# A change to a kernel

A Trainium2 kernel in raw Bass. Each change is traced through the code before it is run; then its result is given, and at the end why.

## The inputs

From the reference program:

~~~python
D_MODEL = 1024
BATCH = 1
SEQ = 512
DEPTH = 1
CHUNK = 64
BAND_CHUNKS = 9
ATTN_HEADS = 8
HEAD_DIM = 64
ATTN_WIDTH = ATTN_HEADS * HEAD_DIM
POOL_WINDOWS = (2, 4, 8, 16)
POOL_GROUPS = len(POOL_WINDOWS)
POOL_WIDTH = D_MODEL // 2
POOL_GROUP_DIM = POOL_WIDTH // POOL_GROUPS
MAX_REL_DIST = 256
N_REL = 2 * MAX_REL_DIST + 1
D_FF = 2816
CONV_WIDTH = 3
N_BRANCH = 2
IN_WIDTH = 3 * ATTN_WIDTH + POOL_WIDTH + N_BRANCH * D_MODEL
EPS = 1e-6
D_MIX = D_MODEL
D_PLE = 256
DA = D_MIX // 2
HA = 4
DA_V = DA // HA
DA_QK = DA_V // 2
DB = D_MIX - DA
HB = 16
DB_H = DB // HB
D_IN = 3 * DA + 3 * DB
GRID_W = 64
WIN_R = 8
WIN_C = 16
Q_COLS = 16
K_COLS = 32
ROPE_THETA = 10000.0
Q_BLOCK = 128
NEG = -1e30
N_GROUPS = 4
EXPERTS_PER_GROUP = 8
N_EXPERTS = N_GROUPS * EXPERTS_PER_GROUP
TOP_K = 2
D_EXPERT = 512
MOE_BLOCK = 128
_drawn_inputs = setup_inputs
def setup_inputs(seed=0):
    out = dict(first_inputs(seed))
    for name, value in second_inputs(seed + 1).items():
        if name != "x":
            out[name + "_2"] = value
    return out
def setup_inputs(seed=0):
    import zlib
    import numpy as np
    out = dict(_drawn_inputs(seed))
    spreads = {}
    factors = {'b_gate': 7.363,
     'rel_bias': 3.162,
     'conv_b': 3.314,
     'g_mix_2': 3.873,
     'g_qa_2': 4.955,
     'g_ka_2': 4.646,
     'lam_q1_2': 3.019,
     'g_sub_2': 5.012,
     'g_qb_2': 8.0,
     'g_kb_2': 8.0,
     'rpb_2': 5.716,
     'g_ffn_2': 3.219,
     'g_plg_2': 32.985,
     'g_ple_2': 35.725}
    for name, (base, spread) in spreads.items():
        noise = np.random.default_rng([zlib.crc32(name.encode()), seed]).standard_normal(out[name].shape)
        drawn = base * np.exp(spread * noise) if base else spread * noise
        out[name] = __import__('jax').numpy.asarray(drawn.astype(out[name].dtype))
    for name, factor in factors.items():
        out[name] = (out[name] * factor).astype(out[name].dtype)
    return out
~~~

## The kernel

This version passes the check below. Parts that the changes do not touch are left out, as marked.

~~~python
from collections import deque
from contextlib import ExitStack
import numpy as np
import concourse.bass as bass
from concourse import mybir
F32 = mybir.dt.float32
F32R = mybir.dt.float32r
I32 = mybir.dt.int32
ACT = mybir.ActivationFunctionType
ALU = mybir.AluOpType
AX = mybir.AxisListType.X
NTOK, D = 512, 1024
TT, KD = 4, 8
UNIT = 2048
NS = 4
NSPLIT = 3
# ... lines 17 to 19 left out
R0 = HT0 + 8192
# ... lines 21 to 29 left out
LAM0 = 0.8 - 0.6 * float(np.exp(0.0))
KB = [0, 8, 24, 32]
# ... lines 32 to 54 left out
def ffn_order():
    steps = [([0, 1, 2], [0, 1])]
    for n in range(1, 5):
# ... lines 58 to 64 stand in the diff
        keys += [("ap", i), ("ga", i), ("gb", i)]
    keys += [("wo", i) for i in range(4)]
# ... lines 67 to 82 left out
def stagger(count, steps, gap=3):
    for n in range(gap * (count - 1) + steps):
        for t in range(count):
            if 0 <= n - gap * t < steps:
                yield t, n - gap * t
class Psum:
    def __init__(self):
        self.filled, self.emptied, self.at, self.turn = [0] * 8, [0] * 8, {}, 0
    def put(self, key, banks=range(8), counted=True):
        b = banks[self.turn % len(banks)]
        self.turn += 1
        self.at[key] = (b, self.filled[b], self.emptied[b])
        self.filled[b] += counted
        self.emptied[b] += 1
class Steps:
    def __init__(self, sem):
        self.sem, self.n = sem, 0
    def mark(self, ins):
        ins.then_inc(self.sem, 1)
        self.n += 1
def build(nc, x_d, wd, w1_d, w3_d, w2_d, cols_d, rows_d, cst_d, wr_d, wpg_d, pT_d, tb_d, nb_d, out_d):
    with ExitStack() as ctx:
        def sb(name, shape, dt=F32):
            return ctx.enter_context(nc.sbuf_tensor(name, shape, dt))
        def sem(name):
            return ctx.enter_context(nc.semaphore(name))
        X = sb("X", [128, TT, D])
        cols = sb("cols", [128, NCOLS])
        rows = sb("rows", [128, NROWS])
        rowb = sb("rowb", [128, D])
# ... lines 113 to 120 left out
        def overlay(name, o, *shape, dt=F32R):
            with ExitStack() as s:
                if o:
                    s.enter_context(nc.sbuf_tensor(name + "_before", [128, o], F32))
                return s.enter_context(nc.sbuf_tensor(name, [128, *shape], dt))
# ... lines 126 to 131 stand in the diff
        ST = [overlay(f"ST{i}", A0 + 10240 + 512 * i, NTOK) for i in range(6)]
        YH, YL = ([overlay(f"{n}{i}", A0 + 13312 + o + 2048 * i, D) for i in range(3)] for n, o in (("YH", 0), ("YL", 1024)))
        PH, PL = ([overlay(f"{n}{i}", A0 + 14336 + o + 4096 * i, UNIT) for i in range(2)]
# ... lines 135 to 140 left out
        def col(name, i=0, n=1):
            o = COLS[name][0]
            return cols[:, o + i:o + i + n]
# ... lines 144 to 149 left out
        ident = con("ident")
        iota = con("iota")
        def mem(o, *shape):
            n = int(np.prod(shape))
            assert o + n <= M_SZ, (o, shape)
            v = M[:, o:o + n]
            if len(shape) == 2:
                v = v.rearrange("p (a b) -> p a b", a=shape[0])
            if len(shape) == 3:
                v = v.rearrange("p (a b c) -> p a b c", a=shape[0], b=shape[1])
            return v
        def region(o, *shape):
            return mem(R0 + o, *shape)
# ... lines 163 to 165 left out
        def stat(n=1):
            a = st[:, o_st[0]:o_st[0] + n]
            o_st[0] += n
            assert o_st[0] <= 1760
            return a
# ... lines 171 to 175 left out
        d_cst, d_cols, d_wpg, d_rows, d_rowb, d_wr, d_pT, d_tb, d_tb2 = (
            sem(n) for n in ("d_cst", "d_cols", "d_wpg", "d_rows", "d_rowb", "d_wr", "d_pT", "d_tb", "d_tb2"))
        d_nb = [sem(f"d_nb{i}") for i in range(2)]
        d_out = [sem(f"d_out{i}") for i in range(3)]
        act_own, dve_own, pool_own = (Steps(sem(n)) for n in ("act_own", "dve_own", "pool_own"))
        n_sqrt, n_scaled, n_hi, n_keep_hi, n_keep_lo = (
            sem(n) for n in ("n_sqrt", "n_scaled", "n_hi", "n_keep_hi", "n_keep_lo"))
# ... lines 183 to 185 left out
        a_neg, a_exp, a_norm, a_pv, ya_hi = (sem(n) for n in ("a_neg", "a_exp", "a_norm", "a_pv", "ya_hi"))
# ... lines 187 to 193 stand in the diff
        o_sq, o_ms, o_sqrt, o_norm, o_hi = (sem(n) for n in ("o_sq", "o_ms", "o_sqrt", "o_norm", "o_hi"))
# ... lines 195 to 199 left out
        ps = Psum()
        six = range(6)
# ... lines 202 to 257 left out
        WOVEN = [(("h", 2 + n // 4, n % 4), j) for n in range(8) for j in range(2)] + [(("vb", f), j) for f in range(4) for j in range(2)]
        woven_by = [min(len(WOVEN), (3 * i + 4) // 2) for i in range(len(DIF) + 3)]
# ... lines 260 to 267 stand in the diff
                ps.put(("ds", i, 1), range(4))
# ... lines 269 to 273 left out
            if i in TURN_AT:
                for t in range(TT):
# ... lines 276 to 292 stand in the diff
                ps.put(("no", (i - 3) // 4), [6 + (i - 3) // 4 % 2], counted=False)
            if 2 <= i <= len(NBR) + 1:
# ... lines 295 to 304 left out
        for key in ("rlt", "rk"):
# ... lines 306 to 360 left out
        def claim(e, key):
            b, _, emptied = ps.at[key]
            if emptied:
                e.wait_ge(out_of[b], emptied)
            return bank[b], full[b]
        def filled(e, key):
            b, n, _ = ps.at[key]
            e.wait_ge(full[b], n + 1)
            return bank[b], out_of[b]
        def held(key):
            b = ps.at[key][0]
            return bank[b], out_of[b]
        def fills_of(key):
            return full[ps.at[key][0]]
        def taken(e, key):
            b, _, n = ps.at[key]
            e.wait_ge(out_of[b], n + 1)
        keys, NDENSE = unit_order()
        unit = {key: n for n, key in enumerate(keys)}
# ... lines 380 to 389 left out
        slot_of, slot_round, slot_after, last_in = {}, {}, {}, {}
        for n in range(NDENSE):
            b = n % NS if n < TWO else (n - TWO) % 2
# ... lines 393 to 400 stand in the diff
                n = to_place.popleft()
                slot_of[n], slot_after[n] = open_slots.popleft()
                slot_round[n] = rounds[slot_of[n]]
# ... lines 404 to 435 left out
        for g, (_, u) in enumerate(QK):
# ... lines 437 to 441 left out
        for key in [("in", 4), ("wo", 0), ("in2", 0), ("in2", 2), ("in2", 4)]:
# ... lines 443 to 459 left out
        def unit_read(e, key):
            by = read_by[key]
            if isinstance(by, int):
                e.wait_ge(w_used, by)
            else:
                b, n, _ = ps.at[by]
# ... lines 466 to 472 stand in the diff
        def split_bufs(n):
            if n < NDENSE:
                return w_hi[SPLIT_BUF[n]], w_lo[SPLIT_BUF[n]]
            return PH[plg_split[n] % 2], PL[plg_split[n] % 2]
        def split_act(e, n):
            hi, _ = split_bufs(n)
            unit_ready(e, n)
            e.activation(hi[:, :], slots[slot_of[n]], ACT.Copy).then_inc(split_hi_done, 1)
        def split_dve(e, n):
            hi, lo = split_bufs(n)
            e.wait_ge(split_hi_done, split_index(n) + 1)
            e.tensor_tensor(lo[:, :], slots[slot_of[n]], hi[:, :], ALU.subtract).then_inc(split_lo_done, 1)
        def next_split_act(e, key):
            unit_read(e, key)
            split_act(e, unit[key] + NSPLIT)
        def next_split_dve(e, key):
            split_dve(e, unit[key] + NSPLIT)
        def split_ready(e, key):
            e.wait_ge(split_lo_done, split_index(unit[key]) + 1)
        def parts(key, k):
            hi, lo = split_bufs(unit[key])
            return (v[:, :].rearrange("p (k n) -> p k n", k=k) for v in (hi, lo))
# ... lines 495 to 501 stand in the diff
        NORM_N = (0, 4, 8, None, 12)
        NORM_ST = [[[stat(), stat(), stat()] for _ in range(TT)] for _ in range(5)]
        eps = con("eps")
        def norm_xs(R, t):
            return NORM_XS[R][t % len(NORM_XS[R])]
        def ht_place(t, h):
            return slice(None), slice(4 * h, 4 * h + 4), slice(t * 128, (t + 1) * 128)
        def load_gain(e, R):
            o = BIG[GAIN_OF[R]]
            e.dma_start(GAIN[R][:, :], rows_d[:, o:o + D].to_broadcast([128, D])).then_inc(d_gain, 16)
        def norm_act(e, R, t, s):
            ss, sq, r = NORM_ST[R][t]
            if s == 0:
# ... lines 515 to 517 left out
                if R in (1, 2):
                    e.wait_ge(xadd, 4 * (R - 1) + t + 1)
# ... lines 520 to 524 left out
                e.activation(sq, ss, ACT.Sqrt, scale=1.0 / D, bias=eps).then_inc(n_sqrt, 1)
            if s == 3 and R != 3:
                for h in range(2):
                    b, _ = filled(e, ("n", R, t, h))
                    e.activation(HTH[ht_place(t, h)], b[:, :].rearrange("p (k n) -> p k n", k=4), ACT.Copy).then_inc(n_hi, 1)
# ... lines 530 to 546 stand in the diff
                                       op1=ALU.mult).then_inc(n_scaled, 1)
            if s == 4 and R != 3:
                for h in range(2):
                    b, empties = held(("n", R, t, h))
                    e.wait_ge(n_hi, 2 * (NORM_N[R] + t) + h + 1)
                    e.tensor_tensor(HTL[ht_place(t, h)], b[:, :].rearrange("p (k n) -> p k n", k=4), HTH[ht_place(t, h)],
                                    ALU.subtract).then_inc(empties, 1)
# ... lines 554 to 563 stand in the diff
                b, fills = claim(e, ("n", R, t, h))
                for k in range(4):
                    at = (4 * h + k) * 128
                    m = e.transpose(b[:, k * 128:(k + 1) * 128], norm_xs(R, t)[:, at:at + 128], ident)
                m.then_inc(fills, 1)
# ... lines 569 to 591 left out
        def res_dve(e, Q, t, s):
# ... lines 593 to 601 left out
            if s == 0 and Q == 1:
                for h in range(2):
                    at = slice(h * 512, (h + 1) * 512)
# ... lines 605 to 624 left out
        def gemm3_T(e, key, n0, out, fills, hi, lo, k0=0):
# ... lines 626 to 631 left out
        ht = [[v[:, k, :] for k in range(KD)] for v in (HTH, HTL)]
# ... lines 633 to 661 left out
        def evac_act(e, dst, key, scale=None):
            b, empties = filled(e, key)
            e.activation(dst, b[:, :], ACT.Copy, **({} if scale is None else {"scale": scale})).then_inc(empties, 1)
        def evac_dve(e, dst, key, scale=None):
            b, empties = filled(e, key)
            if scale is None:
                e.tensor_copy(dst, b[:, :]).then_inc(empties, 1)
            else:
                e.tensor_scalar(dst, b[:, :], scale, None, ALU.mult).then_inc(empties, 1)
        def load_dense(e, n):
            if slot_after[n] is not None:
                e.wait_ge(split_lo_done, slot_after[n] + 1)
            e.dma_start(slots[slot_of[n]], source(keys[n])).then_inc(w_ready[slot_of[n]], 16)
# ... lines 675 to 681 left out
        def load_row(e, name):
            o = BIG[name]
            e.dma_start(rowb[:, :], rows_d[:, o:o + D].to_broadcast([128, D])).then_inc(d_rowb, 16)
# ... lines 685 to 1137 left out
        QN = [region(10240 + 512 * i, 512) for i in range(5)]
        QB = [region(12288 + 512 * i, 512) for i in range(3)] + [rowb[:, 512 * i:512 * i + 512] for i in range(2)]
        T1 = [region(6144 + 512 * i, 512) for i in range(2)]
        T2 = [region(7168 + 512 * i, 512) for i in range(2)]
        QK_ST = [[stat(8) for _ in range(3)] for x in range(8)]
        QB_ST = [[stat(64) for _ in range(3)] for G in (2, 3)]
        ROPE = [rowb[:, 512 * i:512 * i + 512].rearrange("p (i t d) -> p i t d", i=2, t=TT) for i in range(2)]
        SPL = [SPLIT0 + 2 * UNIT * i for i in range(3)]
        vbJ, Vj = mem(SPL[0], 4, 4, 256), mem(SPL[1], 8, 512)
# ... lines 1147 to 1248 left out
        def qk_scale_dve(e, x):
            G, t = x // 4, x % 4
            ss, sq, r = QK_ST[x]
# ... lines 1252 to 1291 left out
        def qb_place(G, t):
# ... lines 1293 to 1307 stand in the diff
                e.wait_ge(h_rope, 8)
                for x in range(8):
                    filled(e, ("ht", x // 4, x % 4))
            if n >= 5:
                filled(e, ("ht", 2 + (n - 5) // 4, (n - 5) % 4))
# ... lines 1313 to 1318 stand in the diff
            e.wait_ge(h_sq, 9 + n)
            ss = QB_ST[G - 2][0]
            e.tensor_reduce(ss[:, 16 * t:16 * t + 16], SQ[0].rearrange("p (h d) -> p h d", h=16), AX, ALU.add).then_inc(h_ms, 1)
        def qb_root_act(e, G):
            ss, sq, r = QB_ST[G - 2]
            e.wait_ge(h_ms, 4 * G + 4)
            e.activation(sq, ss, ACT.Sqrt, scale=1.0 / 32, bias=eps).then_inc(h_sqrt, 1)
        def qb_scale_dve(e, G):
            ss, sq, r = QB_ST[G - 2]
            e.wait_ge(h_sqrt, 8 + G - 1)
            dve_own.mark(e.reciprocal(r, sq))
            e.wait_ge(dve_own.sem, dve_own.n)
            for t in range(TT):
                taken(e, ("h", G, t))
                q3 = qb_place(G, t).rearrange("p (h d) -> p h d", h=16)
                e.tensor_tensor(q3, q3, r[:, 16 * t:16 * t + 16].unsqueeze(2).to_broadcast([128, 16, 32]), ALU.mult).then_inc(h_qn, 1)
        OR = region(10240, 4, 512)
# ... lines 1336 to 1338 left out
        QM = [region(2048 * i, 4, 512) for i in range(2)]
        NB = [mem(SPL[2], 4, 3, 256), mem(2 * UNIT, 4, 3, 256)]
        lam = stat(6)
# ... lines 1342 to 1347 stand in the diff
            unit_read(e, ("in2", 11))
            load_nb(e, 0)
        def spread(e, hg):
            for hh in range(4):
                src = qbT[32 * hh:32 * hh + 32, hg, :].rearrange("p (r j c) -> p j r c", j=4, c=16)
                dst = QM[hg % 2][32 * hh:32 * hh + 32, hh, :].rearrange("p (j r c) -> p j r c", j=4, c=16)
                e.tensor_copy(dst, src).then_inc(q_spread, 1)
            e.wait_ge(q_spread, 4 * hg + 4)
# ... lines 1356 to 1364 left out
        def dif_pe(e):
            for i in range(len(DIF) + 3):
# ... lines 1367 to 1388 left out
                if i >= 3:
# ... lines 1390 to 1393 left out
                    if qt == 0:
                        claim(e, ("do", h))
                    taken(e, ("dt", i - 3))
                    for k in range(4):
# ... lines 1398 to 1416 stand in the diff
                        e.wait_ge(d_mx, 2 * i + s + 1)
# ... lines 1418 to 1421 left out
                        b, empties = held(("ds", i, s))
                        e.activation(E[i % 3], b[:, :], ACT.Exp, bias=nm[:, s:s + 1], accum_out=rs[:, s:s + 1]).then_inc(empties, 1)
                if 2 <= i <= len(DIF) + 1:
# ... lines 1425 to 1437 stand in the diff
                if i >= 3 and DIF[i - 3][1] == 3:
                    h = DIF[i - 3][0]
# ... lines 1440 to 1450 stand in the diff
                                       lam[:, i:i + 1]).then_inc(lam_dot, 1)
            e.wait_ge(lam_exp, 1)
# ... lines 1453 to 1458 stand in the diff
                    for s in range(2):
                        b, _ = filled(e, ("ds", i, s))
                        e.tensor_reduce(nm[:, s:s + 1], b[:, :], AX, ALU.max, negate=True).then_inc(d_mx, 1)
                if 1 <= i <= len(DIF):
# ... lines 1463 to 1470 left out
                    dve_own.mark(e.tensor_scalar(E2[j % 3], E2[j % 3], rr[:, 2:3], None, ALU.mult))
# ... lines 1472 to 1485 stand in the diff
                    b, empties = held(("do", h))
                    e.tensor_copy(OR[:, :, h * 128:(h + 1) * 128],
# ... lines 1488 to 1500 stand in the diff
        catR = [v[:, :, :].rearrange("p f (r c) -> p f r c", c=64) for v in (HTH, HTL)]
# ... lines 1502 to 1537 stand in the diff
                        for f in range(4):
                            taken(e, ("oa", f))
                    b, fills = claim(e, ("o2a", t, h))
                    split_ready(e, ("out2", 2 * h))
                    gemm3_rows(e, ("out2", 2 * h), 0, t, b).then_inc(fills, 1)
                if i >= 3:
                    hg, j = NBR[i - 3]
# ... lines 1545 to 1558 left out
                if 2 <= i <= len(NBR) + 1:
                    e.wait_ge(n_norm, i - 1)
                    for half in range(2):
                        b, fills = claim(e, ("nt", i - 2, half))
                        for g in range(4):
# ... lines 1564 to 1569 stand in the diff
            if i >= 3:
# ... lines 1571 to 1574 left out
        def nbr_act(e):
            taken(e, ("do", 3))
# ... lines 1577 to 1599 stand in the diff
                    for jj in range(4):
                        b, _ = held(("no", hg))
                        e.activation(catR[0][:, 4 + hg, :, 16 * jj:16 * jj + 16],
                                     b[:, jj * 128:(jj + 1) * 128].rearrange("p (r c) -> p r c", c=16),
                                     ACT.Copy).then_inc(no_hi, 1)
# ... lines 1605 to 1612 left out
        def nbr_score_dve(e, i):
            hg, j = NBR[i]
            mx, nm, rs, rr = NBR_ST[i]
            jt = (0, 1, 1, 2)[j]
            e.wait_ge(d_nb[hg % 2], 16 * (hg // 2 + 1))
# ... lines 1618 to 1625 left out
            for hp in range(2):
# ... lines 1627 to 1648 stand in the diff
                    e.wait_ge(n_exp, 4 * i)
# ... lines 1650 to 1666 stand in the diff
                    hg = NBR[i - 3][0]
                    e.wait_ge(no_hi, 4 * hg + 4)
# ... lines 1669 to 1674 left out
        def out2_pe(e):
            for hg in range(4):
                taken(e, ("no", hg))
            for t in range(TT):
                for h in range(2):
                    split_ready(e, ("out2", 2 * h + 1))
                    b, fills = claim(e, ("o2", t, h))
# ... lines 1682 to 1694 stand in the diff
            e.tensor_tensor(dst, b[:, :], dst, ALU.add).then_inc(empties, 1)
        def out2_dve(e):
# ... lines 1697 to 1703 stand in the diff
                norm_dve(e, 3, t, s)
        def out2_pool(e):
# ... lines 1706 to 1713 stand in the diff
                if before == "nbr":
                    taken(e, ("ns", len(NBR) - 1, 1))
                    e.wait_ge(n_exp, 4 * len(NBR))
                    e.wait_ge(n_pv, len(NBR))
# ... lines 1718 to 1749 left out
        def route_logits_pe(e, t):
            if t == 0:
                e.wait_ge(d_wr, 16)
            b, fills = claim(e, ("rl", t))
            for h in range(2):
                taken(e, ("n", 3, t, h))
            for k in range(KD):
                m = e.matmul(b[0:36, 0:128], wr[:, k, :], XNT[:, k, t * 128:(t + 1) * 128], start=(k == 0), stop=(k == KD - 1))
            m.then_inc(fills, 1)
# ... lines 1759 to 1868 left out
        PL_ST = [[stat(2), stat(), stat(), stat(), stat()] for _ in range(TT)]
# ... lines 1870 to 1964 left out
        def moe_act(e):
            for what, i, *half in MOE:
# ... lines 1967 to 1989 left out
                if what == "ple":
                    for t in range(TT):
                        ss2, ss, ms, sq, r = PL_ST[t]
# ... lines 1993 to 1998 left out
        def moe_dve(e):
            for what, i, *half in MOE:
# ... lines 2001 to 2030 left out
                if what == "second":
                    for h in range(2):
                        b, empties = held(("y2", i, h))
                        at = slice(None), slice(h * 512, (h + 1) * 512)
# ... lines 2035 to 2037 left out
                if what == "scatter":
                    for t in (2 * half[0], 2 * half[0] + 1):
                        for h in range(2):
                            dst = X[:, t, h * 512:(h + 1) * 512]
# ... lines 2042 to 2049 left out
        def ple_dve(e, t):
            ss2, ss, ms, sq, r = PL_ST[t]
# ... lines 2052 to 2054 left out
            e.tensor_scalar(ms, ss, 1.0 / D, EPS, ALU.mult, ALU.add).then_inc(pl_ms, 1)
# ... lines 2056 to 2058 left out
            for h in range(2):
                b, empties = held(("pl", t, h))
# ... lines 2061 to 2068 stand in the diff
                    if i == 0:
                        e.wait_ge(rt_w32, 1)
# ... lines 2071 to 2224 left out
        sem(n) for n in ("o_init", "o_load", "o_own", "o_sel", "o_gath", "o_xe", "o_hid", "o_silu", "o_hd", "o_turn", "o_hT",
                         "o_second", "o_y", "o_scat", "o_add"))
# ... lines 2227 to 2234 left out
        for w, src in zip((wA, wB, wC), w_d):
# ... lines 2236 to 2242 left out
        for src, dst in ((RK, rc), (W32, wc)):
# ... lines 2244 to 2410 left out
def kernel(**inputs):
# ... lines 2412 to 2415 left out
    for name, a in _layout({k: np.asarray(v) for k, v in inputs.items()}).items():
        a = np.ascontiguousarray(a)
        arrays[f"in_{name}"] = a
        args.append(nc.dram_tensor(f"in_{name}", a.shape, mybir.dt.from_np(a.dtype), kind="ExternalInput").ap())
# ... lines 2420 to 2423 left out
~~~

## The check

Each version is built for the chip and then run in the instruction-level simulator with its race detector on. The run must end, and the outputs must be finite and agree with the reference within bounds. A version can fail by a data race, a semaphore race, a deadlock, NaN or inf, wrong values, a read of memory that it has not written, or a refusal by the build. The simulator fills memory that was never written with NaN and refuses most reads of bytes that still belong to an earlier tile.

## Change 1, to the kernel above

~~~diff
--- before.py
+++ after.py
@@ -58,7 +58,7 @@
         steps.append(([2 * n + 1, 2 * n + 2], [2 * n, 2 * n + 1] if n < 4 else [8]))
     steps.append(([], [9, 10]))
     return steps
-OUT2 = (0, 2, 3, 1)
+OUT2 = (0, 2, 1, 3)
 def unit_order():
     keys = [("in", i) for i in range(8)]
     for i in range(4):
@@ -126,6 +126,8 @@
         HTH, HTL = overlay("HTH", HT0, KD, NTOK), overlay("HTL", HT0 + 4096, KD, NTOK)
         w_hi = [overlay(f"w_hi{i}", SPLIT0 + 2 * UNIT * i, UNIT) for i in range(NSPLIT)]
         w_lo = [overlay(f"w_lo{i}", SPLIT0 + 2 * UNIT * i + UNIT, UNIT) for i in range(NSPLIT)]
+        w_hi.append(overlay("w_hi3", R0, UNIT))
+        w_lo.append(overlay("w_lo3", R0 + 6144, UNIT))
         AH, AL = overlay("AH", R0, NATILE, NTOK), overlay("AL", R0 + NATILE * NTOK, NATILE, NTOK)
         XSH, XSL = overlay("XSH", A0, TT, D), overlay("XSL", A0 + 4096, TT, D)
         S = overlay("S", A0 + 8192, TT, 4 * C)
@@ -187,7 +189,7 @@
         mixed, mt_hi, mt_lo = sem("mixed"), sem("mt_hi"), sem("mt_lo")
         f_c1, f_gelu, f_prod, f_hi, f_lo = (sem(n) for n in ("f_c1", "f_gelu", "f_prod", "f_hi", "f_lo"))
         h_sq, h_ms, h_sqrt, h_rope, h_qn = (sem(n) for n in ("h_sq", "h_ms", "h_sqrt", "h_rope", "h_qn"))
-        gq_done, lam_dot, lam_exp = sem("gq_done"), sem("lam_dot"), sem("lam_exp")
+        gq_done, gs_done, lam_dot, lam_exp = sem("gq_done"), sem("gs_done"), sem("lam_dot"), sem("lam_exp")
         d_mx, d_w, d_pv = sem("d_mx"), sem("d_w"), sem("d_pv")
         q_spread, n_neg, n_exp, n_norm, n_pv, no_hi = (
             sem(n) for n in ("q_spread", "n_neg", "n_exp", "n_norm", "n_pv", "no_hi"))
@@ -260,8 +262,9 @@
         WOVEN_AT = [WOVEN[woven_by[i - 1] if i else 0:woven_by[i]] for i in range(len(DIF) + 3)]
         DONE_AT = [[key for key, j in at if j] for at in WOVEN_AT]
         done_in = {key: i for i, at in enumerate(DONE_AT) for key in at}
-        TURN_AT = {done_in["h", G, 3] + 2: G for G in (2, 3)}
-        VJ_AT = {16: range(0, 3), 17: range(3, 6), 18: range(6, 8)}
+        ROOT_AT, TURN_AT = {5: 2, 13: 3}, {6: 2, 16: 3}
+        SPLIT_AT = {5: 6, 8: 7, 11: 8}
+        OA_EARLY, NBR_FROM = {17: 0, 18: 1}, 17
         for i in range(len(DIF) + 3):
             if i < len(DIF):
                 ps.put(("ds", i, 0), range(4))
@@ -276,17 +279,23 @@
                     ps.put(("ht", TURN_AT[i], t), range(4))
             if i >= 3 and (i - 3) % 4 == 0:
                 ps.put(("do", (i - 3) // 4), [6 + (i - 3) // 4 % 2], counted=False)
-            for v in VJ_AT.get(i, ()):
-                ps.put(("vj", v), (4, 5))
+            if i in OA_EARLY:
+                ps.put(("oa", OA_EARLY[i]), (4, 5))
+            if i == NBR_FROM:
+                for hp in range(2):
+                    ps.put(("ns", 0, hp), range(4))
         NBR = [(hg, j) for hg in range(4) for j in range(4)]
-        OA_AT = {1: (0, 1), 2: (2, 3)}
-        O2A_AT = {i: (n % 4, n // 4) for n, i in enumerate((3, 5, 6, 8, 10, 12, 13, 15))}
+        OA_AT = {0: 2, 2: 3}
+        VJ_AT = {0: range(0, 4), 1: range(4, 8)}
+        O2A_AT = {i: (n % 4, n // 4) for n, i in enumerate((4, 6, 8, 10, 14, 16, 17, 18))}
         for i in range(len(NBR) + 3):
-            if i < len(NBR):
+            if 0 < i < len(NBR):
                 for hp in range(2):
                     ps.put(("ns", i, hp), six)
-            for h in OA_AT.get(i, ()):
-                ps.put(("oa", h), six)
+            for v in VJ_AT.get(i, ()):
+                ps.put(("vj", v), six)
+            if i in OA_AT:
+                ps.put(("oa", OA_AT[i]), six)
             if i in O2A_AT:
                 ps.put(("o2a", *O2A_AT[i]), six)
             if i >= 3 and (i - 3) % 4 == 0:
@@ -393,8 +402,8 @@
             slot_of[n], slot_round[n], slot_after[n] = b, rounds[b], last_in.get(b)
             rounds[b] += 1
             last_in[b] = n
-        open_slots = deque([(slot_of[n], n) for n in (NDENSE - 2, NDENSE - 1)] + [(i, "nbr") for i in (2, 3, 7, 9, 10, 11, 6)]
-                           + [(i, "out2") for i in (8, 4, 5)])
+        open_slots = deque([(slot_of[n], n) for n in (NDENSE - 2, NDENSE - 1)] + [(i, "nbr") for i in (2, 3, 9, 11, 6)]
+                           + [(i, "out2") for i in (7, 10, 8, 4, 5)])
         to_place = deque(range(NDENSE, len(keys)))
         def place():
             while open_slots and to_place:
@@ -466,7 +475,7 @@
                 e.wait_ge(full[b], n + 1)
         def unit_ready(e, n):
             e.wait_ge(w_ready[slot_of[n]], 16 * (slot_round[n] + 1))
-        SPLIT_BUF = [n % NSPLIT for n in range(69)] + [0, 0, 2, 0]
+        SPLIT_BUF = [n % NSPLIT for n in range(69)] + [0, 2, 0, 3]
         plg_split = {unit["plg", i]: i for i in range(4)}
         def split_index(n):
             return n if n < NDENSE else NDENSE + plg_split[n]
@@ -495,7 +504,7 @@
         FACC = region(6144, 4, 1024)
         XNT = area(8192, 8, 512)
         NORM_XS = ([region(8256 + 1024 * i, 1024) for i in range(4)], [region(1024 * i, 1024) for i in range(4)],
-                   [FACC[:, t, :] for t in range(TT)], [region(o, 1024) for o in (5120, 8192, 9216)],
+                   [FACC[:, t, :] for t in range(TT)], [*(region(o, 1024) for o in (5120, 8192, 9216)), rowb[:, :]],
                    [area(1024 * i, 1024) for i in range(3)])
         GAIN = (region(4096, 1024), region(4096, 1024), region(12288, 1024), region(12288, 1024), rowb)
         GAIN_OF = ("mix_pre", "ffn_pre", "mix2", "ffn2", "plg")
@@ -530,17 +539,13 @@
             if s == 3 and R == 3:
                 b, empties = filled(e, ("n", 3, t, 0))
                 e.activation(XNT[ht_place(t, 0)], b[:, :].rearrange("p (k n) -> p k n", k=4), ACT.Copy).then_inc(empties, 1)
-                filled(e, ("o2", 3, 1))
-                e.activation(XSH[:, t, :], norm_xs(R, t), ACT.Copy).then_inc(n_keep_hi, 1)
         def norm_dve(e, R, t, s):
             ss, sq, r = NORM_ST[R][t]
             if s == 1:
                 e.wait_ge(n_sqrt, 4 * R + t + 1)
                 dve_own.mark(e.reciprocal(r, sq))
                 e.wait_ge(d_gain, 16 * (R + 1))
-                if t == 3 and R == 3:
-                    e.wait_ge(n_keep_lo, 1)
-                if t == 3 and R in (3, 4):
+                if t == 3 and R == 4:
                     filled(e, ("n", R, 0, 1))
                 e.wait_ge(dve_own.sem, dve_own.n)
                 e.scalar_tensor_tensor(out=norm_xs(R, t), in0=X[:, t, :], scalar=r, in1=GAIN[R][:, :], op0=ALU.mult,
@@ -554,10 +559,13 @@
             if s == 3 and R == 3:
                 b, empties = filled(e, ("n", 3, t, 1))
                 e.tensor_copy(XNT[ht_place(t, 1)], b[:, :].rearrange("p (k n) -> p k n", k=4)).then_inc(empties, 1)
-        def keep_pool(e, t, s):
-            if s == 4:
-                e.wait_ge(n_keep_hi, t + 1)
-                e.tensor_tensor(XSL[:, t, :], norm_xs(3, t), XSH[:, t, :], ALU.subtract).then_inc(n_keep_lo, 1)
+        def keep_act(e, t):
+            e.wait_ge(n_scaled, 4 * 3 + t + 1)
+            filled(e, ("o2", 3, 1))
+            e.activation(XSH[:, t, :], norm_xs(3, t), ACT.Copy).then_inc(n_keep_hi, 1)
+        def keep_pool(e, t):
+            e.wait_ge(n_keep_hi, t + 1)
+            e.tensor_tensor(XSL[:, t, :], norm_xs(3, t), XSH[:, t, :], ALU.subtract).then_inc(n_keep_lo, 1)
         def norm_pe(e, R, t):
             e.wait_ge(n_scaled, 4 * R + t + 1)
             for h in range(2):
@@ -1293,15 +1301,6 @@
             return QB[(4 * (G - 2) + t) % 5]
         def woven_act(e, key):
             b, empties = filled(e, key)
-            if key[0] == "vb":
-                f = key[1]
-                if f == 0:
-                    unit_read(e, ("in2", 9))
-                b4 = b[:, :].rearrange("p (r c) -> p r c", c=64)
-                for j in range(4):
-                    a = e.activation(vbJ[:, f, j, :].rearrange("p (r c) -> p r c", c=32), b4[:, :, KB[j]:KB[j] + 32], ACT.Copy)
-                a.then_inc(empties, 1)
-                return
             _, G, t = key
             n = 4 * (G - 2) + t
             if n == 0:
@@ -1313,6 +1312,22 @@
             e.wait_ge(h_ms, 8 + n)
             e.activation(SQ[0], b[:, :], ACT.Square).then_inc(h_sq, 1)
             e.activation(qb_place(G, t), b[:, :], ACT.Copy).then_inc(empties, 1)
+        def vb_parts(e, key):
+            b, empties = filled(e, key)
+            unit_read(e, ("in2", 9))
+            b4 = b[:, :].rearrange("p (r c) -> p r c", c=64)
+            for j in range(4):
+                yield vbJ[:, key[1], j, :].rearrange("p (r c) -> p r c", c=32), b4[:, :, KB[j]:KB[j] + 32], j == 3, empties
+        def vb_act(e, key):
+            for dst, src, last, empties in vb_parts(e, key):
+                a = e.activation(dst, src, ACT.Copy)
+                if last:
+                    a.then_inc(empties, 1)
+        def vb_dve(e, key):
+            for dst, src, last, empties in vb_parts(e, key):
+                a = e.tensor_copy(dst, src)
+                if last:
+                    a.then_inc(empties, 1)
         def woven_dve(e, key):
             _, G, t = key
             n = 4 * (G - 2) + t
@@ -1342,6 +1357,7 @@
         lam_t = [stat(64), stat(64)]
         DIF_ST = [[stat(2), stat(2), stat(3)] for _ in DIF]
         OA_ST = [stat(16) for _ in range(3)]
+        gs_ = stat()
         def load_nb(e, hg):
             e.dma_start(NB[hg % 2], nb_d[hg, :, :].rearrange("p (h j k) -> p h j k", h=4, j=3)).then_inc(d_nb[hg % 2], 16)
         def dif_sp(e):
@@ -1398,19 +1414,50 @@
                         m = e.matmul(held(("do", h))[0][:, qt * 128:(qt + 1) * 128], WT[(i - 3) % 3][:, k * 128:(k + 1) * 128],
                                      Va[:, k, h * 128:(h + 1) * 128], start=(k == 0), stop=(k == 3))
                     m.then_inc(d_pv, 1)
-                for v in VJ_AT.get(i, ()):
-                    b, fills = claim(e, ("vj", v))
-                    if v == 0:
-                        for f in range(4):
-                            taken(e, ("vb", f))
-                    for f in range(4):
-                        m = e.transpose(b[:, f * 128:(f + 1) * 128], vbJ[:, f, v // 2, v % 2 * 128:(v % 2 + 1) * 128], ident)
-                    m.then_inc(fills, 1)
+                if i in OA_EARLY:
+                    oa_pe(e, OA_EARLY[i])
+                if i == NBR_FROM:
+                    nbr_scores_pe(e, 0)
+        def oa_pe(e, h):
+            b, fills = claim(e, ("oa", h))
+            e.wait_ge(o_norm, h + 1)
+            for t in range(TT):
+                m = e.transpose(b[:, t * 128:(t + 1) * 128], OR[:, t, h * 128:(h + 1) * 128], ident)
+            m.then_inc(fills, 1)
+        def oa_root_act(e, hs):
+            ss, sd, r = OA_ST
+            at = slice(4 * hs[0], 4 * hs[-1] + 4)
+            e.wait_ge(o_ms, hs[-1] + 1)
+            e.activation(sd[:, at], ss[:, at], ACT.Sqrt, scale=1.0 / 128, bias=eps).then_inc(o_sqrt, 1)
+        def oa_scale_dve(e, n, hs):
+            ss, sd, r = OA_ST
+            at = slice(4 * hs[0], 4 * hs[-1] + 4)
+            e.wait_ge(o_sqrt, n + 1)
+            dve_own.mark(e.reciprocal(r[:, at], sd[:, at]))
+            for h in hs:
+                taken(e, ("do", h))
+            e.wait_ge(dve_own.sem, dve_own.n)
+            for h in hs:
+                o3 = OR[:, :, h * 128:(h + 1) * 128]
+                e.tensor_tensor(o3, o3, r[:, 4 * h:4 * h + 4].unsqueeze(2).to_broadcast([128, 4, 128]), ALU.mult).then_inc(o_norm, 1)
+        def oa_hi_act(e, h):
+            b, _ = filled(e, ("oa", h))
+            if h == 0:
+                filled(e, ("vb", 3))
+                e.wait_ge(gs_done, 1)
+            e.activation(HTH[:, h, :], b[:, :], ACT.Copy, scale=gs_).then_inc(o_hi, 1)
+        def oa_lo_dve(e, h):
+            b, empties = held(("oa", h))
+            e.wait_ge(o_hi, h + 1)
+            e.scalar_tensor_tensor(out=HTL[:, h, :], in0=b[:, :], scalar=gs_, in1=HTH[:, h, :], op0=ALU.mult,
+                                   op1=ALU.subtract).then_inc(empties, 1)
         def dif_act(e):
             e.wait_ge(lam_dot, 2)
             e.activation(lam[:, 2:4], lam[:, 0:2], ACT.Exp).then_inc(lam_exp, 1)
             e.wait_ge(split_lo_done, TWO)
             for i in range(len(DIF) + 3):
+                if i == 5:
+                    next_split_act(e, ("in2", SPLIT_AT[i]))
                 if i < len(DIF):
                     nm, rs, rr = DIF_ST[i]
                     for s, E in enumerate((E1, E2)):
@@ -1425,13 +1472,15 @@
                     if i >= 5:
                         e.wait_ge(d_pv, i - 4)
                     evac_act(e, WT[(i - 2) % 3], ("dt", i - 2))
-                for G in (2, 3):
-                    if i == done_in["h", G, 3] + 1:
-                        for u in ((6, 7), (8,))[G - 2]:
-                            next_split_act(e, ("in2", u))
-                        qb_root_act(e, G)
+                if i in ROOT_AT:
+                    qb_root_act(e, ROOT_AT[i])
                 for key in DONE_AT[i]:
-                    woven_act(e, key)
+                    if key[0] == "h":
+                        woven_act(e, key)
+                    elif key[1] % 2 == 0:
+                        vb_act(e, key)
+                if i in SPLIT_AT and i > 5:
+                    next_split_act(e, ("in2", SPLIT_AT[i]))
                 if i in TURN_AT:
                     for t in range(TT):
                         qk_turn_act(e, 4 * TURN_AT[i] + t)
@@ -1440,11 +1489,12 @@
                     e.wait_ge(d_pv, i - 2)
                     e.wait_ge(o_ms, h)
                     e.activation(SQ[1], held(("do", h))[0][:, :], ACT.Square).then_inc(o_sq, 1)
-                for v in VJ_AT.get(i, ()):
-                    if v % 2 == 0:
-                        evac_act(e, Vj[:, v, :], ("vj", v))
-            filled(e, ("vj", 7))
-            split_act(e, unit["out2", 0])
+                if i == 16:
+                    oa_root_act(e, (0, 1, 2))
+                if i == 18:
+                    oa_root_act(e, (3,))
+                if i in OA_EARLY:
+                    oa_hi_act(e, OA_EARLY[i])
         def dif_dve(e):
             for i, (a_, b_) in enumerate((("lq1", "lk1"), ("lq2", "lk2"))):
                 e.tensor_tensor_reduce(lam_t[i], row(a_), row(b_), 1.0, 0.0, ALU.mult, ALU.add,
@@ -1453,6 +1503,7 @@
             dve_own.mark(e.tensor_tensor(lam[:, 4:5], lam[:, 2:3], lam[:, 3:4], ALU.subtract))
             e.wait_ge(dve_own.sem, dve_own.n)
             dve_own.mark(e.tensor_scalar(lam[:, 5:6], lam[:, 4:5], LAM0, None, ALU.add))
+            e.tensor_scalar(gs_, col("g_sub"), 1.0 - LAM0, None, ALU.mult).then_inc(gs_done, 1)
             for i in range(len(DIF) + 3):
                 if i < len(DIF):
                     nm, rs, rr = DIF_ST[i]
@@ -1472,14 +1523,17 @@
                     e.wait_ge(dve_own.sem, dve_own.n)
                     e.scalar_tensor_tensor(out=E1[j % 3], in0=E1[j % 3], scalar=rr[:, 0:1], in1=E2[j % 3], op0=ALU.mult,
                                            op1=ALU.subtract).then_inc(d_w, 1)
-                for G in (2, 3):
-                    if i == done_in["h", G, 3] + 1:
-                        for u in ((6, 7), (8,))[G - 2]:
-                            next_split_dve(e, ("in2", u))
-                        qb_scale_dve(e, G)
+                if i in SPLIT_AT:
+                    next_split_dve(e, ("in2", SPLIT_AT[i]))
+                if i in ROOT_AT:
+                    qb_scale_dve(e, ROOT_AT[i])
                 for key in DONE_AT[i]:
                     if key[0] == "h":
                         woven_dve(e, key)
+                    elif key[1] % 2:
+                        vb_dve(e, key)
+                if i == 16:
+                    oa_scale_dve(e, 0, (0, 1, 2))
                 if i >= 3 and DIF[i - 3][1] == 3:
                     h = DIF[i - 3][0]
                     e.wait_ge(o_sq, h + 1)
@@ -1488,13 +1542,12 @@
                                   b[:, :].rearrange("p (q d) -> p q d", q=4)).then_inc(empties, 1)
                     e.tensor_reduce(OA_ST[0][:, 4 * h:4 * h + 4], SQ[1].rearrange("p (q d) -> p q d", q=4), AX,
                                     ALU.add).then_inc(o_ms, 1)
-                for v in VJ_AT.get(i, ()):
-                    if v % 2:
-                        evac_dve(e, Vj[:, v, :], ("vj", v))
-            split_dve(e, unit["out2", 0])
-        gs_ = stat()
-        N_SC = [mem(3 * UNIT + 1024, 4, 256), region(4096, 4, 256)]
-        N_P = [region(5120, 4, 256), region(12288, 4, 256), rowb[:, :].rearrange("p (a b) -> p a b", a=4)]
+                if i == 18:
+                    oa_scale_dve(e, 1, (3,))
+                if i in OA_EARLY:
+                    oa_lo_dve(e, OA_EARLY[i])
+        N_SC = [region(12288, 4, 256), region(4096, 4, 256)]
+        N_P = [rowb[:, :].rearrange("p (a b) -> p a b", a=4), region(5120, 4, 256), mem(3 * UNIT + 1024, 4, 256)]
         N_PT = [spare[:, :].rearrange("p (a b) -> p a b", a=8), region(10240, 8, 128)]
         NBR_ST = [[stat(4) for _ in range(4)] for _ in NBR]
         k4 = kbT.rearrange("p f (r c) -> p f r c", c=64)
@@ -1502,36 +1555,43 @@
         def nbr_sp(e):
             taken(e, ("do", 3))
             load_nb(e, 1)
+            load_dense(e, NDENSE - 2)
             for hg in (2, 3):
-                load_dense(e, NDENSE - 4 + hg)
                 for hp in range(2):
                     taken(e, ("ns", 4 * hg - 5, hp))
                 load_nb(e, hg)
+            load_dense(e, NDENSE - 1)
         def nbr_pool(e):
             for hg in (2, 3):
                 for hp in range(2):
                     filled(e, ("ns", 4 * hg - 5, hp))
                 spread(e, hg)
+        def nbr_scores_pe(e, i):
+            hg, j = NBR[i]
+            e.wait_ge(q_spread, 4 * hg + 4)
+            if i == 0:
+                for t in range(TT):
+                    taken(e, ("ht", 3, t))
+            for hp in range(2):
+                b, fills = claim(e, ("ns", i, hp))
+                for hh in (2 * hp, 2 * hp + 1):
+                    m = e.matmul(b[:, hh % 2 * 256:hh % 2 * 256 + 256], QM[hg % 2][:, hh, 128 * j:128 * j + 128],
+                                 k4[:, hg, :, KB[j]:KB[j] + 32], start=True, stop=True)
+                m.then_inc(fills, 1)
         def nbr_pe(e):
             for i in range(len(NBR) + 3):
-                if i < len(NBR):
-                    hg, j = NBR[i]
-                    e.wait_ge(q_spread, 4 * hg + 4)
-                    if i == 0:
-                        for t in range(TT):
-                            taken(e, ("ht", 3, t))
-                    for hp in range(2):
-                        b, fills = claim(e, ("ns", i, hp))
-                        for hh in (2 * hp, 2 * hp + 1):
-                            m = e.matmul(b[:, hh % 2 * 256:hh % 2 * 256 + 256], QM[hg % 2][:, hh, 128 * j:128 * j + 128],
-                                         k4[:, hg, :, KB[j]:KB[j] + 32], start=True, stop=True)
-                        m.then_inc(fills, 1)
-                for h in OA_AT.get(i, ()):
-                    b, fills = claim(e, ("oa", h))
-                    e.wait_ge(o_norm, h + 1)
-                    for t in range(TT):
-                        m = e.transpose(b[:, t * 128:(t + 1) * 128], OR[:, t, h * 128:(h + 1) * 128], ident)
+                if 0 < i < len(NBR):
+                    nbr_scores_pe(e, i)
+                for v in VJ_AT.get(i, ()):
+                    b, fills = claim(e, ("vj", v))
+                    if v == 0:
+                        for f in range(4):
+                            taken(e, ("vb", f))
+                    for f in range(4):
+                        m = e.transpose(b[:, f * 128:(f + 1) * 128], vbJ[:, f, v // 2, v % 2 * 128:(v % 2 + 1) * 128], ident)
                     m.then_inc(fills, 1)
+                if i in OA_AT:
+                    oa_pe(e, OA_AT[i])
                 if i in O2A_AT:
                     t, h = O2A_AT[i]
                     if t == h == 0:
@@ -1564,6 +1624,7 @@
                             m = e.transpose(b[:, g * 128:(g + 1) * 128], N_P[(i - 2) % 3][:, g, half * 128:(half + 1) * 128],
                                             ident)
                         m.then_inc(fills, 1)
+        O2_SPLIT = {2: 0, 12: 2, 13: 1, 15: 3}
         def nbr_exp_act(e, i):
             mx, nm, rs, rr = NBR_ST[i]
             e.wait_ge(n_neg, i + 1)
@@ -1577,23 +1638,19 @@
             for i in range(len(NBR) + 3):
                 if i < len(NBR):
                     nbr_exp_act(e, i)
-                if i == 0:
-                    ss, sd, r = OA_ST
-                    e.wait_ge(o_ms, 4)
-                    e.activation(sd, ss, ACT.Sqrt, scale=1.0 / 128, bias=eps).then_inc(o_sqrt, 1)
-                for h in OA_AT.get(i, ()):
-                    b, _ = filled(e, ("oa", h))
-                    e.activation(HTH[:, h, :], b[:, :], ACT.Copy, scale=gs_).then_inc(o_hi, 1)
-                if i == 9:
-                    unit_read(e, ("out2", 0))
-                    split_act(e, unit["out2", 2])
-                if i == 14:
-                    taken(e, ("ns", 11, 0))
-                    taken(e, ("ns", 11, 1))
-                    split_act(e, unit["out2", 3])
-                if i == len(NBR) + 1:
-                    unit_read(e, ("out2", 2))
-                    split_act(e, unit["out2", 1])
+                for v in VJ_AT.get(i, ()):
+                    if v % 2 == 0:
+                        evac_act(e, Vj[:, v, :], ("vj", v))
+                if i in OA_AT:
+                    oa_hi_act(e, OA_AT[i])
+                if i in O2_SPLIT:
+                    filled(e, {2: ("vj", 7), 12: ("ns", 11, 1), 13: ("o2a", 3, 0), 15: ("ns", 11, 1)}[i])
+                    if i >= 12:
+                        for hp in range(2):
+                            taken(e, ("ns", 11, hp))
+                    if i == 15:
+                        e.wait_ge(q_spread, 16)
+                    split_act(e, unit["out2", O2_SPLIT[i]])
                 if i >= 3 and NBR[i - 3][1] == 3:
                     hg = NBR[i - 3][0]
                     e.wait_ge(n_pv, i - 2)
@@ -1627,22 +1684,9 @@
                 taken(e, ("ns", i, hp))
             e.tensor_scalar(nm, mx, -1.0, None, ALU.mult).then_inc(n_neg, 1)
         def nbr_dve(e):
-            dve_own.mark(e.tensor_scalar(gs_, col("g_sub"), 1.0 - LAM0, None, ALU.mult))
-            taken(e, ("do", 3))
             for i in range(len(NBR) + 3):
                 if i < len(NBR):
                     nbr_score_dve(e, i)
-                if i == 0:
-                    ss, sd, r = OA_ST
-                    e.wait_ge(o_sqrt, 1)
-                    dve_own.mark(e.reciprocal(r, sd))
-                    for h in range(4):
-                        taken(e, ("do", h))
-                    e.wait_ge(dve_own.sem, dve_own.n)
-                    for h in range(4):
-                        o3 = OR[:, :, h * 128:(h + 1) * 128]
-                        e.tensor_tensor(o3, o3, r[:, 4 * h:4 * h + 4].unsqueeze(2).to_broadcast([128, 4, 128]),
-                                        ALU.mult).then_inc(o_norm, 1)
                 if 1 <= i <= len(NBR):
                     mx, nm, rs, rr = NBR_ST[i - 1]
                     P = N_P[(i - 1) % 3]
@@ -1650,17 +1694,13 @@
                     dve_own.mark(e.reciprocal(rr, rs))
                     e.wait_ge(dve_own.sem, dve_own.n)
                     e.tensor_tensor(P, P, rr.unsqueeze(2).to_broadcast([128, 4, 256]), ALU.mult).then_inc(n_norm, 1)
-                for h in OA_AT.get(i, ()):
-                    b, empties = held(("oa", h))
-                    e.wait_ge(o_hi, h + 1)
-                    e.scalar_tensor_tensor(out=HTL[:, h, :], in0=b[:, :], scalar=gs_, in1=HTH[:, h, :], op0=ALU.mult,
-                                           op1=ALU.subtract).then_inc(empties, 1)
-                if i == 9:
-                    split_dve(e, unit["out2", 2])
-                if i == 14:
-                    split_dve(e, unit["out2", 3])
-                if i == len(NBR) + 1:
-                    split_dve(e, unit["out2", 1])
+                for v in VJ_AT.get(i, ()):
+                    if v % 2:
+                        evac_dve(e, Vj[:, v, :], ("vj", v))
+                if i in OA_AT:
+                    oa_lo_dve(e, OA_AT[i])
+                if i in O2_SPLIT:
+                    split_dve(e, unit["out2", O2_SPLIT[i]])
                 if i in O2A_AT:
                     out2_add(e, "o2a", *O2A_AT[i])
                 if i >= 3 and NBR[i - 3][1] == 3:
@@ -1682,13 +1722,19 @@
                     gemm3_rows(e, ("out2", 2 * h + 1), 4, t, b).then_inc(fills, 1)
                 if t == 2:
                     norm_pe(e, 3, 0)
-            for t in range(1, TT):
-                norm_pe(e, 3, t)
-                route_logits_pe(e, t - 1)
-            route_logits_pe(e, 3)
+            norm_pe(e, 3, 1)
+            norm_pe(e, 3, 2)
+            for t in range(2):
+                route_logits_pe(e, t)
+            norm_pe(e, 3, 3)
+            for t in range(2, TT):
+                route_logits_pe(e, t)
+        NORM3 = [(0, 0), (0, 1), (1, 0), (1, 1), (0, 3), (2, 0), (2, 1), (1, 3), (3, 0), (2, 3), (3, 1), (3, 3)]
         def out2_act(e):
-            for t, s in stagger(TT, 5, 3):
+            for t, s in NORM3:
                 norm_act(e, 3, t, s)
+            for t in range(TT):
+                keep_act(e, t)
         def out2_add(e, name, t, h):
             dst = X[:, t, h * 512:(h + 1) * 512]
             b, empties = filled(e, (name, t, h))
@@ -1697,7 +1743,7 @@
             for t in range(TT):
                 for h in range(2):
                     taken(e, ("o2a", t, h))
-            for t, s in stagger(TT, 5, 3):
+            for t, s in NORM3:
                 if s == 0:
                     for h in range(2):
                         out2_add(e, "o2", t, h)
@@ -1706,8 +1752,11 @@
             taken(e, ("no", 3))
             e.wait_ge(n_pv, len(NBR))
             load_gain(e, 3)
-            for t, s in stagger(TT, 5, 3):
-                keep_pool(e, t, s)
+            for t in range(TT):
+                keep_pool(e, t)
+            for h in range(2):
+                filled(e, ("n", 3, 3, h))
+            load_row(e, "ple")
         def expert_loads(e):
             for n in range(NDENSE, len(keys)):
                 before = slot_after[n]
@@ -2061,8 +2110,6 @@
                 e.scalar_tensor_tensor(out=PN[:, t, h * 512:(h + 1) * 512], in0=b[:, :], scalar=r,
                                        in1=rowb[:, h * 512:(h + 1) * 512], op0=ALU.mult, op1=ALU.mult).then_inc(empties, 1)
         def moe_pool(e):
-            e.wait_ge(h_rope, 8)
-            load_row(e, "ple")
             for what, i, *half in MOE:
                 if what == "gather":
                     e.wait_ge(m_s, i + 1)
~~~

### Trace

1. The diff, in order.
   - `OUT2` becomes (0, 2, 1, 3). `w_hi3` is added at R0 and `w_lo3` at R0+6144. `gs_done` is added.
   - `ROOT_AT`, `TURN_AT`, `SPLIT_AT` and `OA_EARLY` retime the dif loop. `ns 0` moves to dif trip 17 and `vj` moves to nbr trips 0 and 1.
   - Slots 7 and 10 open after out2. `SPLIT_BUF` ends in [0, 2, 0, 3].
   - `NORM_XS[3]` gains `rowb`. The keep work is split into `keep_act` and `keep_pool`.
   - vb evacuation is divided between ACT and DVE. The oa work gets helpers. `N_SC` and `N_P` are permuted.
   - The `NORM3` order is new. `load_row("ple")` moves into `out2_pool`.

2. Woven schedule. `woven_by[i] = min(24, (3i+4)//2)` gives 2, 3, 5, 6, 8, 9, 11, 12, 14, 15, 17, 18, 20, 21, 23, 24. `h,2,3` is index 7 and ends at trip 4. `h,3,3` is index 15 and ends at trip 10. The vb finals, indices 17, 19, 21 and 23, fall in trips 11, 12, 14 and 15. Roots at 5 and 13 follow their groups, and turns at 6 and 16 follow the roots. These placements close.

3. Do out2 splits match their counters? Old keys 0, 2, 3, 1 matched the old splits at trips 9, 14 and 17. The new keys and `O2_SPLIT` {2:0, 12:2, 13:1, 15:3} both give 0, 2, 1, 3. By unit order the buffers are 0, 2, 0, 3.
   - Buffer 0 holds vbJ, and `filled(vj,7)` covers its last read.
   - Buffer 2 holds NB[0], and `taken(ns,11,hp)` covers it.
   - Buffer 0 is reused at trip 13, after `filled(o2a,3,0)`.
   - Buffer 3 covers QM[0], last read by `ns 11`. `q_spread` 16 proves that the spreads are finished.

   The places of `qbT` and the higher slots are left out.

4. oa timing. `o_ms` reaches 3 at trip 14 (h=2), before ACT's root at trip 16. At trip 18 ACT squares, DVE reduces h=3 to `o_ms` 4, ACT takes the root, and DVE scales. PE's oa 0 and oa 1 need `o_norm` 1 and 2, which come from trip 16. `o_hi` increments run 0, 1, 2, 3. This closes.

5. Nbr buffers. N_P[0] is `rowb` and N_SC[0] is region 12288, both former QB memory. `nbr_scores_pe(0)` waits for `taken(ht,3,t)` before filling `ns 0`, so the QB reads precede both. N_PT[1] overlays OR. Its first transpose is PE trip 3, behind oa 3 at trip 2, and the Trainium skill's TensorE page says matmuls complete in program order. `gs_` is now written before `gs_done`, and ACT waits for that at h=0.

6. Splits inside the dif loop. `next_split_act(e, key)` splits `unit[key] + NSPLIT`, so `SPLIT_AT = {5: 6, 8: 7, 11: 8}` produces in2 units 9, 10 and 11. On trip 5 the split comes first. On trips 8 and 11 ACT runs `for key in DONE_AT[i]` and only then `if i in SPLIT_AT and i > 5`.
   - Trip 8: `DONE_AT[8]` holds `h,3,2`, which belongs to the group before vb and does not need unit 10.
   - Trip 11: `DONE_AT[11]` holds `("vb", 0)`, and 0 % 2 == 0 sends it to `vb_act`, which waits at `filled(e, ("vb", 0))`. The old code split unit 11 at `done_in["h", 3, 3] + 1`, also trip 11, but ahead of `woven_act`.

7. Does vb 0 need unit 11? The PE lines for woven work are left out. A unit is 2048 columns, and a 512-wide group over K = 8 tiles takes 4096, so two units. The printed out2 code divides such a pair by contraction half: `gemm3_rows(e, ("out2", 2 * h), 0, t, b)` and `gemm3_rows(e, ("out2", 2 * h + 1), 4, t, b)`. `gemm3_T` takes a `k0` too, and WOVEN gives each vb tile two steps j. Twelve in2 units make vb the pair 10 and 11, consistent with vbJ waiting for unit 9 to be read. With contraction halves, step j=1 of vb 0, index 17, reads unit 11. A column split of in2 would escape this, and the source layout is not printed.

8. Following that reading at trip 11: ACT waits for vb 0 to fill. PE cannot fill it before `split_lo_done` covers unit 11. DVE, at its own trip 11, waits in `split_dve` for `split_hi_done` of unit 11. That increment comes from ACT's `split_act`, queued behind the waiting `vb_act`. ACT's queue is strict FIFO, so nothing overtakes. Three engines close a cycle on every schedule.

9. The norm and out2 tail. `n(3,2)` now issues ahead of rl 0. Its claims depend on per-bank counts, and the puts are left out. `NORM3` on DVE adds o2 for t=0 and t=1 before `(0, 3)`, with no visible cycle.

10. `rowb` at the end. `keep_pool(e, 3)` reads `norm_xs(3, 3)`, which is `rowb`, on Pool. Then come `filled(n,3,3,h)` and `load_row(e, "ple")`, whose DMA writes `rowb`. PE's reads are covered by `filled`, and ACT's by `n_keep_hi` 4. Does anything cover Pool's own read? `n_keep_lo` is incremented but not awaited here. The Trainium skill's GPSIMD page says a following Pool instruction does not wait for every core to finish the previous one. The removed code had `rowb` outside `NORM_XS[3]`, so this hazard is new. It is a possible data race, reached long after trip 11.

11. Weighing. The trip 11 inversion stands earliest and, if in2 pairs split by contraction half as out2 does, is certain on every schedule. The `rowb` overwrite is visible in printed lines but comes later. The forecast is a hang in the dif loop, with a race on `rowb` as the alternative should vb 0 not need unit 11.

Verdict before the run: it deadlocks (chance of passing: 17 in 100).

### Result

The version failed with a data race.

~~~text
RaceCondition: Single-core race (core 0)
WRITE(rowb) without proper synchronization with prior op READ(rowb) which is Pool instruction #135, but this WRITE is only synchronized with Pool instructions through #130. The current op is SDMA packets on SWDGE queue 0 (qPoolDynamic) engines 0,1,2,3,4,5,6,7,8,9,10,11,12,13,14,15 (#17 on engine 0).
Prior Instruction I-896 :  PL TensorTensor wait:S[n_keep_hi]>=4 out=[dt.float32r@XSL_set+3072:[[4096, 128], [1, 1024]]] in=[dt.float32@rowb_set:[[1024, 128], [1, 1024]], dt.float32r@XSH_set+3072:[[4096, 128], [1, 1024]]] op=AluOpType.subtract  update:S[n_keep_lo]++1
Current Instruction I-899 :  PL DMACopy wait:S[full7]>=25 out=[dt.float32@rowb_set:[[1024, 128], [1, 1024]]] in=[dt.float32@in_rows_set+2048:[[0, 128], [1, 1024]]] queue=qPoolDynamic mode=Copy oob_is_err=True cce_op=AluOpType.bypass single_packet=False ant_dge_precooked=False  update:S[d_rowb]+=16
~~~

## Trying a fix

Step 10 found this: Pool #135, I-896, is `keep_pool` at t=3 reading `rowb`, and I-899 is the "ple" load, synchronized only through #130. The load needs `n_keep_lo` at 4, awaited before `load_row(e, "ple")`, so all four subtractions have finished.

~~~diff
--- before.py
+++ after.py
@@ -1757,4 +1757,5 @@
             for h in range(2):
                 filled(e, ("n", 3, 3, h))
+            e.wait_ge(n_keep_lo, TT)
             load_row(e, "ple")
         def expert_loads(e):
~~~

The four `keep_pool` calls are already queued ahead and raise `n_keep_lo` to 4, so the wait ends and covers the read of `rowb`; `filled` covers PE and `n_keep_hi` covers ACT. No cycle or count is added. The run came past the dif loop, so step 7's unit reading did not hold. The remaining risk lies after this load: reused slots and `rowb` readers in left-out MoE code may hide a second fault. Chance of passing: 83 in 100.

The patched version passed the check.

The run confirms that waiting for `n_keep_lo` at 4 removes the reported race and that no second fault shows in the check; the patched version was not run on a chip. The patch cures the fault. It gives up only the overlap of the "ple" load with the last subtracts; the overlap with the one at t=3, which reads `rowb`, was the race itself. The rest of the change stands.

## Why change 1 failed

The rule that decides the case comes from the message, which counts the DMA as ordered only behind Pool instructions that it is synchronized with. The Trainium skill's GPSIMD page agrees: completion gates what waits on the semaphore and does not hold back the next Pool instruction.

Before the change `NORM_XS[3]` did not contain `rowb`, so no keep subtract read the buffer that the "ple" load fills.

The trace in hindsight. Step 10 had the fault: "`n_keep_lo` is incremented but not awaited here". Steps 7, 8 and 11 ranked a hang above it. Step 7 assumed that the two steps j of a vb tile divide by contraction half, so that vb 0 needs in2 unit 11, and called this "consistent" without a line that fixes the in2 layout. The run got behind the whole dif loop, so no cycle stood at trip 11.

The printed removed code does not decide the layout either. `next_split_act(e, ("in2", u))` for u = 8 ran at `done_in["h", 3, 3] + 1`, which is trip 11, and vb 0 was the first vb tile. That shows only when unit 11 was split, not which tile needs it. A column split, which step 7 itself named, leaves vb 0 free of unit 11. The missing wait rested wholly on printed lines and deserved first rank over a cycle that hung on an assumption.

To carry over. When a buffer read by a compute instruction is then overwritten by a DMA, even one issued from the same engine, look for a wait or an explicit drain that covers that reader's completion; here the waits for other engines' earlier reads did not cover it. Rank such a fault, visible in printed lines, above a deadlock that needs an assumed data layout.
